# A change to a kernel

A Trainium2 kernel in Tile. Each change is traced through the code before it is run; then its result is given, and at the end why.

## The inputs

From the reference program:

~~~python
D_MODEL = 1024
BATCH = 1
SEQ = 1024
DEPTH = 2
DEC_BATCH = 8
DEC_SEQ = 1
PAST_LEN = 8192
PAGE_SIZE = 128
N_META = 16
EPS = 1e-6
GLA_HEADS = 4
GLA_DK = 64
GLA_DV = 128
GLA_RANK = 16
GLA_TAU = 16.0
GLA_CHUNK = 64
GLA_K = GLA_HEADS * GLA_DK
GLA_V = GLA_HEADS * GLA_DV
S5_GROUPS = 32
S5_H = 16
S5_P = 64
S5_W = S5_GROUPS * S5_H
IN0 = 2 * GLA_K + 2 * GLA_V + GLA_RANK + S5_W
SPLIT0 = [GLA_K, 2 * GLA_K, 2 * GLA_K + GLA_V, 2 * GLA_K + 2 * GLA_V, 2 * GLA_K + 2 * GLA_V + GLA_RANK]
RNN_W = 1536
RNN_BLOCKS = 16
RNN_BW = RNN_W // RNN_BLOCKS
RNN_C = 8.0
RNN_CONV = 4
D_FF = 2816
FFN_CONV = 3
kernel_name = 'hybrid_gla_s5_rglru_convffn_step'
~~~

The reference program's inputs, by name, type and shape:

~~~text
x_prompt: float32 [1, 1024, 1024]
x_sample: float32 [8, 1, 1024]
state_gla: float32 [8, 4, 64, 128]
state_s5_re: float32 [8, 32, 64]
state_s5_im: float32 [8, 32, 64]
state_rglru: float32 [8, 1536]
cache_rglru_conv: float32 [8, 3, 1536]
cache_ffn_conv: float32 [2, 8, 2, 2816]
meta_tokens: float32 [16, 1024]
norm_mix_0: float32 [1024]
w_in_0: float32 [1024, 2064]
w_alpha_0: float32 [16, 256]
b_alpha_0: float32 [256]
gla_norm_0: float32 [4, 128]
s5_lam_re: float32 [32, 64]
s5_lam_im: float32 [32, 64]
s5_log_dt: float32 [32]
s5_b_re: float32 [32, 64, 16]
s5_b_im: float32 [32, 64, 16]
s5_c_re: float32 [32, 16, 64]
s5_c_im: float32 [32, 16, 64]
s5_d: float32 [32, 16]
s5_w_glu: float32 [512, 512]
s5_b_glu: float32 [512]
w_out_0: float32 [1024, 1024]
norm_mix_1: float32 [1024]
w_in_1: float32 [1024, 3072]
rnn_conv_w: float32 [4, 1536]
rnn_conv_b: float32 [1536]
rnn_w_a: float32 [16, 96, 96]
rnn_b_a: float32 [16, 96]
rnn_w_x: float32 [16, 96, 96]
rnn_b_x: float32 [16, 96]
rnn_lam: float32 [1536]
w_out_1: float32 [1536, 1024]
norm_ffn: float32 [2, 1024]
ffn_w_up: float32 [2, 1024, 5632]
ffn_conv_w: float32 [2, 3, 2816]
ffn_conv_b: float32 [2, 2816]
ffn_w_down: float32 [2, 2816, 1024]
norm_final: float32 [1024]
~~~

## The kernel

This version passes the check below. Parts that the changes do not touch are left out, as marked.

~~~python
import math
from contextlib import ExitStack
from itertools import chain
import concourse.bass as bass
import concourse.tile as tile
from concourse import mybir
from concourse._compat import with_exitstack
F32 = mybir.dt.float32
F32R = mybir.dt.float32r
I32 = mybir.dt.int32
ACTF = mybir.ActivationFunctionType
ALU = mybir.AluOpType
# ... lines 13 to 20 stand in the diff
FCH = [(0, 384), (384, 384), (768, 280)]
HALF = 524
LEV = (64, 32, 16, 8, 4, 2, 1)
NFF = 22
NRN = 12
# ... lines 26 to 29 left out
CV_BA = CV_RC + 5 * NRN
CV_BX = CV_BA + NRN
# ... lines 32 to 35 left out
def hybrid_step_kernel(ctx: ExitStack, tc: tile.TileContext, a: dict):
    nc = tc.nc
    V, A, P, PE = nc.vector, nc.scalar, nc.gpsimd, nc.tensor
    def tt(o, x, y, op, eng=None):
        return (eng or V).tensor_tensor(out=o, in0=x, in1=y, op=op)
    def stt(o, x, s, y, op0, op1):
        V.scalar_tensor_tensor(out=o, in0=x, scalar=s, in1=y, op0=op0, op1=op1)
    def ts(o, x, s1, o1, s2=None, o2=None):
        if s2 is None:
            V.tensor_scalar(out=o, in0=x, scalar1=s1, scalar2=None, op0=o1)
        else:
            V.tensor_scalar(out=o, in0=x, scalar1=s1, scalar2=s2, op0=o1, op1=o2)
    cst = ctx.enter_context(tc.tile_pool(name="cst", bufs=1))
    tp = ctx.enter_context(tc.tile_pool(name="tp", bufs=2))
    wp = ctx.enter_context(tc.tile_pool(name="wp", bufs=3))
    ps = ctx.enter_context(tc.tile_pool(name="ps", bufs=8, space=PSUM))
    dr = ctx.enter_context(tc.tile_pool(name="dr", bufs=1, space=DRAM))
    def bank():
        return ps.tile([128, 512], F32, name="bank", bufs=4)
    CV = cst.tile([128, NCV], F32, name="CV")
    A.dma_start(out=CV, in_=a["cv"])
    ones = cst.tile([128, 128], F32, name="ones")
# ... lines 58 to 63 stand in the diff
    ts(hbg, CV[:, CV_BGLU:CV_BGLU + 4], 0.5, MUL)
    ID = cst.tile([128, 128], F32, name="ID")
    A.dma_start(out=ID, in_=a["ident"])
# ... lines 67 to 69 left out
        A.copy(out=h, in_=x)
        tt(l, x, h.bitcast(F32), SUB)
    def split_gain(h, l, x, gain):
        A.activation(out=h, in_=x, func=ACTF.Copy, scale=CV[:, gain:gain + 1])
        stt(l, x, CV[:, gain:gain + 1], h.bitcast(F32), MUL, SUB)
    early_w = [False]
    def load_w(src, n=1024, pool=None):
        h = (pool or wp).tile([128, 1024], F32R, name="whi")
        l = (pool or wp).tile([128, 1024], F32R, name="wlo")
        for c in range(0, n, 512):
            m = min(512, n - c)
            r = wp.tile([128, 512], F32, name="wraw")
            nc.sync.dma_start(out=r[:, :m], in_=src[:, c:c + m])
            with tc.high_priority() if early_w[0] else ExitStack():
                split(h[:, c:c + m], l[:, c:c + m], r[:, :m])
        return h, l
    def mm3(out, ws, xs, first=True, last=True):
        n = len(ws)
        for i, ((wh, wl), (xh, xl)) in enumerate(zip(ws, xs)):
            PE.matmul(out=out, lhsT=wh, rhs=xh, start=first and i == 0, stop=False)
            PE.matmul(out=out, lhsT=wh, rhs=xl, start=False, stop=False)
            PE.matmul(out=out, lhsT=wl, rhs=xh, start=False, stop=last and i == n - 1)
# ... lines 92 to 94 left out
    def cols(hl, c0, n):
        return [(h[:, c0:c0 + n], l[:, c0:c0 + n]) for h, l in hl]
# ... lines 97 to 110 left out
        A.activation(out=out, in_=p[:, :n], func=ACTF.Sqrt, bias=eps, scale=1.0 / 1024)
        V.reciprocal(out=out, in_=out)
# ... lines 113 to 122 left out
    qk = q0.enter_context(tc.tile_pool(name="qk", bufs=1))
    RB = qk.tile([128, T], F32, name="RB")
    RT = cst.tile([128, 9], F32, name="RT")
    evs = ExitStack()
    ev = evs.enter_context(tc.tile_pool(name="ev", bufs=2))
    s5 = ExitStack()
    s5p = s5.enter_context(tc.tile_pool(name="s5", bufs=1, side="right"))
    def s4(shape, nm, tag=None):
        return s5p.tile(shape, F32, name=nm, tag=tag or nm, bufs=3 if tag == "t4" else 1)
    def s5_consts():
# ... lines 133 to 135 left out
        SM = sml("sm", (128, 3, 32))
        A.dma_start(out=SM, in_=a["s5sm"])
        lr, li, ldt = SM[:, 0], SM[:, 1], SM[:, 2]
# ... lines 139 to 188 left out
        for lo, hi, by in ((2, 3, 1), (3, 5, 2), (5, 9, 4)):
# ... lines 190 to 197 left out
        V.reciprocal(out=den, in_=den)
        ts(nr, PWr[:, :, 1], 1.0, SUB)
        ni = PWi[:, :, 1]
        tt(ta, nr, lr, MUL)
# ... lines 202 to 204 left out
        tt(ta, ni, lr, MUL)
# ... lines 206 to 208 left out
        Fr = s5p.tile([128, 32, 8], F32, name="s5Fr", tag="s5f1")
        Fi = s5p.tile([128, 32, 8], F32, name="s5Fi", tag="s5f2")
        cm(Fr, Fi, PWr[:, :, 0:8], PWi[:, :, 0:8], fr.unsqueeze(2).to_broadcast([128, 32, 8]),
# ... lines 212 to 223 stand in the diff
        ts(d["P1"][hi], PWi[hi], -1.0, MUL)
        ts(d["P2"][lo], PWi[lo], -1.0, MUL)
        ts(d["P2"][hi], PWr[hi], -1.0, MUL)
        A1, U8, R8 = sml("A1", (128, 3, 16)), sml("U8", (128, 2, 16)), sml("R8", (128, 16))
        for par, rows in ((0, lo), (1, hi)):
            for src, dst in ((PWr[:, :, 1], A1[:, 0]), (PWi[:, :, 1], A1[:, 1]), (cs, U8[:, 0]), (sn, U8[:, 1]), (mag, R8)):
                V.tensor_copy(out=dst[rows], in_=src[rows].rearrange("p (i two) -> p i two", two=2)[:, :, par])
        ts(A1[:, 2], A1[:, 1], -1.0, MUL)
        d["A1"], d["U8"], d["R8"], d["cm"] = A1, U8, R8, cm
        d["D16"] = s5p.tile([16, 32], F32, name="s5D16")
        A.dma_start(out=d["D16"], in_=a["s5d"])
# ... lines 235 to 238 left out
        for _ in range(3):
# ... lines 240 to 265 left out
    NG, NI = 8, 4
    def s5_tables(bi, d):
        g0 = bi * NG
        CA = s5p.tile([128, NG, 9, 16], F32, name="s5CA", bufs=2)
        G = s5p.tile([128, NG, 128], F32, name="s5G")
        TT = s5p.tile([128, NG, 128], F32, name="s5TT", bufs=2)
# ... lines 272 to 276 left out
        for q in range(NG // 4):
            gs, ls = g0 + 4 * q, 4 * q
# ... lines 279 to 293 left out
            p = ps.tile([128, 4, 128], F32, name="p", tag="aux", bufs=4)
            for j in range(4):
                PE.transpose(out=p[:, j], in_=E[:, j].rearrange("p d h -> p (d h)"), identity=ID)
            A.copy(out=G[:, ls:ls + 4, 0:128], in_=p)
            p = ps.tile([128, 4, 128], F32, name="p", tag="aux", bufs=4)
            for j in range(4):
                PE.matmul(out=p[:16, j], lhsT=E[:, j, 7], rhs=CA[:, ls + j, 0:8].rearrange("p d h -> p (d h)"),
# ... lines 301 to 303 left out
            tt(dd16, ID[:16, :16].unsqueeze(1).to_broadcast([16, 4, 16]),
# ... lines 305 to 311 stand in the diff
        CA, G, TT = tabs
        g0, i0 = bi * NG, bi * NI
        U = ev.tile([128, NG, 146], F32, name="s5U", tag="uf", bufs=3)
        P.memset(U[:, :, 0:8], 0.0)
# ... lines 316 to 323 stand in the diff
            for par in range(2):
                p = ps.tile([128, 2, 146], F32, name="p", tag="aux", bufs=4)
                for jj in range(m):
                    lg = 2 * (j + jj) + par
                    PE.matmul(out=p[:, jj, 0:138], lhsT=G[:, lg, 0:128], rhs=U[:, lg, 0:138], start=True, stop=True)
                for ri in range(2):
                    A.copy(out=VR[par * 64:par * 64 + 64, ri, j:j + m], in_=p[ri * 64:ri * 64 + 64, :m, 0:138])
        sl = slice(i0, i0 + NI)
# ... lines 332 to 338 left out
        def wb(ri):
# ... lines 340 to 353 left out
        for ri in range(2):
            for i in range(NI):
                V.tensor_tensor_scan(out=ZB[:, ri, i], data0=d["R8"][:, i0 + i:i0 + i + 1].to_broadcast([128, NC]),
# ... lines 357 to 363 stand in the diff
        tt(XR[:, 2, 1], XR[:, 0, 0], A1[:, 1, sl].unsqueeze(2).to_broadcast([128, NI, 8]), MUL)
        tt(XR[:, 1], XR[:, 1], XR[:, 2], ADD)
        tt(SO[:, :, :, 0:8], XR[:, 1], VR[:, :, :, 0:8], ADD)
# ... lines 367 to 369 left out
        XP = s5p.tile([128, NG, 138], F32, name="s5XP")
# ... lines 371 to 380 left out
    def s5_out(bi, tabs, st):
        CA, G, TT = tabs
        U, XP = st
# ... lines 384 to 394 left out
    def x_load(i):
        xv = a["xT"].rearrange("(k p) t -> p k t", p=128)
        c0, n = NCH[i]
        for k in range(0, 8, 2):
            if i * 4 + k // 2 == len(XS):
                for j, tag in enumerate(("s5WC", "s5WS")):
# ... lines 401 to 408 left out
                xc = s5p.tile([128, 2, 352], F32, name="xc", tag=tag, bufs=2 if tag in ("s5CA", "s5TT") else 1)
# ... lines 410 to 416 stand in the diff
            split_gain(HL[k][0][:, c0:c0 + n], HL[k][1][:, c0:c0 + n], xc[:, :n], CV_G0 + k)
            sumsq_step(acc, xc[:, :n], n, k == 0)
        return acc
    def proj(idx, cb):
        w = load_w(a["w0f"][idx])
        for c0, n in NCH:
            p = bank()
            mm3(p[:, :n], kslices(w), cols(HL, c0, n))
# ... lines 425 to 431 stand in the diff
            ws.append(load_w(a["w0f"][ft]))
# ... lines 433 to 442 left out
        for c0, n in NCH:
# ... lines 444 to 450 stand in the diff
                if first and i == 1:
                    rinv_from(acc, n, RB[:, c0:c0 + n])
            for uf, p in zip(ufs, pp):
                cb(uf, c0, n, p)
        for ft, uf in zip(fts, ufs):
# ... lines 456 to 462 stand in the diff
            tt(z, p[:, :n], RB[:, c0:c0 + n], MUL)
# ... lines 464 to 468 left out
    def token_scales():
        for i in range(9):
            n = min(128, T - i * 128)
            p = bank()
# ... lines 473 to 489 stand in the diff
        w = wp.tile([128, 8, 32], F32R, name="whi")
        split(w[:, :, 0:16], w[:, :, 16:32], r)
        for c0, n in NCH:
            p = bank()
            for k in range(8):
                for i in range(2):
# ... lines 496 to 508 stand in the diff
            wv += [(h[:, k * 256:k * 256 + 256], l[:, k * 256:k * 256 + 256]) for k in range(4)]
        for i in range(9):
            n = min(128, T - i * 128)
            p = bank()
            mm3(p[:n, :256], cols(HL, i * 128, n), wv)
# ... lines 514 to 539 stand in the diff
    WA = gp.tile([32, 256], F32, name="WA")
    for i in range(2):
        A.dma_start(out=WA[16 * i:16 * i + 16], in_=a["w_alpha"])
    MK = gp.tile([128, 7, 64], I32, name="MK")
    A.dma_start(out=MK, in_=a["masks"])
    O2 = gp.tile([128, 2], F32, name="O2")
# ... lines 546 to 552 stand in the diff
        for c0, n in NCH:
            p = ps.tile([128, 512], F32, name="p", tag="aux", bufs=4)
            PE.matmul(out=p[:, :n], lhsT=WA[:, t * 128:(t + 1) * 128], rhs=LRT[0][:, c0:c0 + n], start=True, stop=True)
            ts(B[:, t, c0:c0 + n], p[:, :n], bal, ADD, 0.0, ALU.min)
            A.activation(out=ZL[t][:, c0:c0 + n], in_=p[:, :n], func=ACTF.Abs, bias=bal)
    for t in range(2):
        A.activation(out=ZL[t], in_=ZL[t], func=ACTF.Exp, scale=-1.0)
    for t in range(2):
        A.activation(out=ZL[t], in_=ZL[t], func=ACTF.Ln, bias=1.0)
        tt(B[:, t], B[:, t], ZL[t], SUB)
        for t0, n in [(0, 16)] + [(16 + 128 * i, 128) for i in range(8)]:
            V.tensor_tensor_scan(out=B[:, t, t0:t0 + n], data0=B[:, t, t0:t0 + n], data1=B[:, t, t0:t0 + n],
                                 initial=0.0, op0=ADD, op1=ALU.bypass)
    A.activation(out=EAS, in_=B[:, :, TP:], func=ACTF.Exp, scale=1.0 / 16)
# ... lines 567 to 569 left out
    def half_split(h, l, x):
# ... lines 571 to 577 stand in the diff
            wg += [[(h[:, (m * 4 + k) * 128:(m * 4 + k + 1) * 128], l[:, (m * 4 + k) * 128:(m * 4 + k + 1) * 128])
                    for k in range(4)] for m in range(2)]
        n = 276
# ... lines 581 to 587 stand in the diff
                nc.sync.dma_start(out=yc[k].rearrange("p (t c) -> p t c", t=2), in_=ys[k][t0:t0 + 2].rearrange("t p c -> p t c"))
                split(*yhl[k], yc[k])
            for m in range(4):
                p = bank()
                mm3(p[:, :n], wg[m], yhl)
# ... lines 593 to 597 left out
                hv = h[:, :TP].rearrange("p (c t) -> p t c", t=8)[:, t0:t0 + 2]
# ... lines 599 to 603 left out
    def norm(items, n):
        k = len(items)
        ss = gp.tile([128, 4, 4], F32, name="ss", bufs=2)
        for j, (o, _) in enumerate(items):
# ... lines 608 to 611 left out
        A.activation(out=sk, in_=sk, func=ACTF.Sqrt, scale=4.0 / 128, bias=eps4[:n])
        V.reciprocal(out=sk, in_=sk)
        for j, (o, t0) in enumerate(items):
# ... lines 615 to 619 left out
            for h in range(4):
                nc.sync.dma_start(out=gt_[:, h, :n], in_=gdr[h][:, t0:t0 + n])
                stt(gt_[:, h, :n], pt[:, h, :n], CV[:, CV_GN + h:CV_GN + h + 1], gt_[:, h, :n], MUL, MUL)
                split(mix[h][0][:, t0:t0 + n], mix[h][1][:, t0:t0 + n], gt_[:, h, :n])
    def new_o(po, n):
        o = gp.tile([128, 4, 128], F32, name="oc", bufs=4)
        A.copy(out=o[:n], in_=po[:n])
        return o
    def new_qb(pool, tag, bufs):
        qz = pool.tile([128, 2, 2, 256], F32, name="qz", tag=tag, bufs=bufs)
        P.memset(qz[0:64, 1], 0.0)
# ... lines 631 to 637 stand in the diff
        PD = gp.tile([128, 2, n], F32, name="PD", tag="lv", bufs=3)
        tt(PD, q, k, MUL)
        pd = ps.tile([128, 4, 4], F32, name="p", tag="aux", bufs=4)
# ... lines 641 to 644 left out
        V.tensor_copy(out=dg[:C, :nch], in_=pd[:C, :nch])
# ... lines 646 to 648 left out
        for h in LEV:
# ... lines 650 to 656 stand in the diff
            lvv, bb, qv = bv(lv), bv(b), bv(q)
# ... lines 658 to 661 left out
            for par in range(2):
                rows = slice(par * 64, par * 64 + 64)
                tt(qz[rows, par, :, :n // 2].rearrange("p t (c x) -> p t c x", x=h), lvv[rows, :, :, h:], qv[rows, :, :, h:], MUL)
# ... lines 665 to 675 left out
            for i, pa in enumerate(pas):
# ... lines 677 to 682 left out
                else:
                    mk = MK[:C, LEV.index(h), :H].rearrange("p (c x) -> p c x", x=h)
                    V.copy_predicated(out=to[:, :, :C].rearrange("p a (c x) -> p a c x", x=2 * h)[:, :, :, h:],
                                      mask=mk.unsqueeze(1).to_broadcast([C, 4 * cs, C // (2 * h), h]),
                                      data=pv.rearrange("p a (c x) -> p a c x", x=h))
        yield
# ... lines 689 to 695 stand in the diff
            bl = B[:, :, t0 + c * C + C - 1:t0 + c * C + C]
            vt = gp.tile([128, 512], F32, name="vt", bufs=3)
            nc.sync.dma_start(out=vt[:C], in_=vdr[sl])
# ... lines 699 to 726 left out
            for hp in range(2):
                for par in range(2):
                    rows = slice(par * 64, par * 64 + 64)
                    e_ = slice(par * 128, par * 128 + 128)
                    if first:
                        V.tensor_copy(out=S[rows, hp, e_], in_=pS[rows, hp, e_])
                    else:
                        stt(S[rows, hp, e_], S[rows, hp, e_], ebl[rows, hp], pS[rows, hp, e_], MUL, ADD)
            done.append((new_o(po, C), t0 + c * C))
            if group is not done and len(done) == group:
                norm(done, C)
# ... lines 738 to 744 stand in the diff
        for par in range(2):
            P.tensor_copy(out=qs[par * 64:par * 64 + 64, par, :, :, 0], in_=Q[par * 64:par * 64 + 64, :, TP:])
        for hp in range(2):
            for s0 in (0, 4):
                SS = gp.tile([128, 4, 128], F32, name="SS", tag="vt", bufs=3)
                nc.sync.dma_start(out=SS, in_=a["st0"][:, hp, s0:s0 + 4])
                VB = gp.tile([128, 4, 128], F32, name="VB", tag="vt", bufs=3)
                for par in range(2):
                    hd = 2 * hp + par
                    nc.sync.dma_start(out=VB[par * 64:par * 64 + 64],
                                      in_=vdr[TP + s0:TP + s0 + 4, hd * 128:hd * 128 + 128].unsqueeze(0).to_broadcast([64, 4, 128]))
# ... lines 756 to 766 left out
    def weave(*gens):
        gens = list(gens)
        while gens:
            for g in list(gens):
                if next(g, gens) is gens:
                    gens.remove(g)
    def steps(f, args):
        for x in args:
            f(x)
# ... lines 776 to 782 stand in the diff
                wh, wl = load_w(a["w_out0"][1, m // 2])
            w = kslices((wh[:, m % 2 * 512:], wl[:, m % 2 * 512:]), 4)
            for c0, n in NCH:
                p = bank()
                mm3(p[:, :n], w, cols(mix[4:], c0, n))
                with tc.high_priority():
# ... lines 789 to 791 left out
    def take(g, n):
        for _ in range(n):
            next(g)
            yield
    at0, at1 = new_att(), new_att()
# ... lines 797 to 804 stand in the diff
    norm(head, 16)
    qz = new_qb(qk, "RB", 1)
    with ExitStack() as es:
        weave(levels(528, 4, 128, at1, qz), glu(es.enter_context(tc.tile_pool(name="yp", bufs=1))))
    es = ExitStack()
    wo = wout_s5(es.enter_context(tc.tile_pool(name="wst", bufs=2)))
    weave(apply(16, 4, 128, at0, 4), take(wo, 3))
    gla_samples()
    weave(apply(528, 4, 128, at1, 2), wo)
# ... lines 814 to 818 left out
    xp = ctx.enter_context(tc.tile_pool(name="xp", bufs=1, side="right"))
    X = [xp.tile([128, T], F32, name=f"X{k}") for k in range(8)]
    LATE = 2
    class Next:
# ... lines 823 to 827 left out
        def finish(self, before=None):
            while self.late and (before is None or self.late[0][0] <= before):
                _, c0, n = self.late.pop(0)
                rinv_from(self.acc[c0], n, self.RB[:, c0:c0 + n])
        def step(self, m, c0, n):
            self.n_ += 1
            self.finish(self.n_ - LATE)
            x = X[m][:, c0:c0 + n]
            split_gain(self.HL[m][0][:, c0:c0 + n], self.HL[m][1][:, c0:c0 + n], x, self.gain + m)
            if m == 0:
                self.acc[c0] = tp.tile([128, 352], F32, name="acc", bufs=3)
# ... lines 839 to 845 stand in the diff
            nc.sync.dma_start(out=X[m][:, c0:c0 + n], in_=xdr[m][:, c0:c0 + n])
        if m % 2 == 0:
            wh, wl = load_w(a["w_out0"][0, m // 2])
        w = kslices((wh[:, m % 2 * 512:], wl[:, m % 2 * 512:]), 4)
        for c0, n in NCH:
            p = bank()
            mm3(p[:, :n], w, cols(mix[:4], c0, n))
            tt(X[m][:, c0:c0 + n], X[m][:, c0:c0 + n], p[:, :n], ADD)
            nx.step(m, c0, n)
    l0.close()
    def ffn(layer, nx, final):
        HL, RB = nx.HL, nx.RB
        with ExitStack() as es:
# ... lines 859 to 867 left out
            def wb(j):
                return wv[:, j].unsqueeze(2).to_broadcast([128, NFF, 8])
            pt = fp.tile([128, NFF, 8], F32, name="pt", bufs=1)
            tt(pre, FC[:, :, 0], wb(0), MUL, P)
            tt(pre, pre, wb(3), ADD, P)
            tt(pt, FC[:, :, 1], wb(1), MUL, P)
            tt(pre, pre, pt, ADD, P)
            P.tensor_copy(out=FC[:, :, 0], in_=FC[:, :, 1])
            def up(idx, cb):
                w = load_w(a["w_up"][layer, idx])
# ... lines 878 to 889 stand in the diff
                stt(C[:, :TP], R[:, 0:TP], cw(0, t), C[:, :TP], MUL, ADD)
# ... lines 891 to 897 left out
                def cb(c0, n, p):
                    s = slice(c0, c0 + n)
# ... lines 900 to 903 left out
            def down(ts_, hs, last):
                ws = [load_w(a["w_dn"][layer, t], pool=(fx, None, wx, None)[i] if last else None) for i, t in enumerate(ts_)]
# ... lines 906 to 909 left out
                nxt = Next(CV_G1) if last and not final else None
# ... lines 911 to 926 left out
            fx = es.enter_context(tc.tile_pool(name=f"fx{layer}", bufs=1))
# ... lines 928 to 932 left out
            hs = [hidden(t) for t in ts_]
            fs.close()
            wx = es.enter_context(tc.tile_pool(name=f"wx{layer}", bufs=1))
# ... lines 936 to 942 left out
        for c0, n, p in fdone:
# ... lines 944 to 956 left out
    def final_step(m, c0, n, fx, add):
        x = X[m][:, c0:c0 + n]
        end = c0 == FCH[-1][0]
# ... lines 960 to 970 left out
        else:
            sumsq_step(facc[c0], x, n, m == 0, fx, 384, V if end else P)
# ... lines 973 to 977 left out
        if m == 7:
            with tc.issue_after(add.ins):
# ... lines 980 to 988 stand in the diff
        rp = es.enter_context(tc.tile_pool(name="rp", bufs=1))
        HL, RB = nx.HL, nx.RB
        RC = rp.tile([128, NRN, 3, 8], F32, name="RC")
        A.dma_start(out=RC, in_=a["rcache"])
        H0 = rp.tile([128, NRN, 8], F32, name="H0")
        A.dma_start(out=H0, in_=a["rstate"])
        rwv = CV[:, CV_RC:CV_RC + 5 * NRN].rearrange("p (j t) -> p j t", j=5)
        pre = rp.tile([128, NRN, 8], F32, name="rpre")
        pt = rp.tile([128, NRN, 8], F32, name="rpt")
# ... lines 998 to 1021 left out
        A.activation(out=e1, in_=r_, func=ACTF.Tanh, scale=0.5)
        ts(e2, e1, -1.0, MUL, 1.0, ADD)
        V.reciprocal(out=e2, in_=e2)
# ... lines 1025 to 1028 left out
        V.tensor_copy(out=ni_, in_=n_)
        tt(e1, e1, ni_.bitcast(F32), MUL)
        ts(e2, e1, 2.0, ADD)
        V.reciprocal(out=e2, in_=e2)
# ... lines 1033 to 1035 left out
        for c in (11, 9, 7, 5, 3, 1):
            tt(pz, pz, z2, MUL)
            ts(pz, pz, 1.0 / c, ADD)
        tt(pz, pz, z, MUL)
        ts(z, lam, -1.0, MUL, 0.0, ALU.max)
        stt(z, pz, 2.0, z, MUL, ADD)
        ts(spn, z, -4.0, MUL)
        ts(sp2, z, 2.0, MUL)
        hba = rp.tile([128, 2 * NRN + 8], F32, name="hba")
        ts(hba, CV[:, CV_BA:CV_BA + 2 * NRN + 8], 0.5, MUL)
        tails = rp.tile([128, NRN, 3], F32, name="tails")
        P.memset(tails, 0.0)
# ... lines 1048 to 1054 stand in the diff
            x3 = rp.tile([96, HALF], F32, name="rx3")
            for j in range(3):
                t = 3 * G + j
                w = load_w(a["w_in1"][t])
                R = rp.tile([128, 3 + HALF], F32, name="rR", bufs=2)
                P.tensor_copy(out=R[:, 0:3], in_=tails[:, t])
# ... lines 1061 to 1067 stand in the diff
                    P.tensor_copy(out=tails[:, t], in_=R[:, HALF:HALF + 3])
                else:
# ... lines 1070 to 1076 left out
                if half == 1:
# ... lines 1078 to 1082 left out
                xcs.append(xc)
                xhl.append((xh, xl))
            xh = rp.tile([96, HALF], F32R, name="rxh", bufs=4)
            xl = rp.tile([96, HALF], F32R, name="rxl", bufs=4)
# ... lines 1087 to 1093 stand in the diff
            igs = [rp.tile([128, HALF], F32, name="rig", bufs=3) for _ in range(3)]
            avs = []
            for b in (3, 0, 1, 2):
                for gi, (o, base) in enumerate(((rs, CV_BA), (igs, CV_BX))):
                    z = slice((gi * 4 + b) * 96, (gi * 4 + b) * 96 + 96)
                    if b < 3:
                        to, c = o[b], base - CV_BA + 3 * G + b
                    else:
                        to, c = rp.tile([96, HALF], F32, name="rg3", bufs=2), 2 * NRN + gi * 4 + G
                    for c0, n in HCH:
# ... lines 1104 to 1110 left out
            for j in range(3):
                t = 3 * G + j
                av = rp.tile([128, HALF], F32, name="ra", bufs=3)
                A.activation(out=av, in_=rs[j], func=ACTF.Exp, scale=spn[:, t:t + 1], bias=spn[:, t:t + 1])
                avs.append(av)
            for j in range(3):
                t = 3 * G + j
                last = A.activation(out=rs[j], in_=rs[j], func=ACTF.Tanh, scale=sp2[:, t:t + 1], bias=sp2[:, t:t + 1])
# ... lines 1119 to 1125 stand in the diff
                stt(r, av, 1.0, r, ADD, MUL)
                stt(ig, ig, 0.5, r, MUL, MUL)
                V.tensor_tensor_scan(out=r[:, :npr], data0=av[:, :npr], data1=ig[:, :npr],
                                     initial=hprev[:, t:t + 1], op0=MUL, op1=ADD)
                if half == 0:
                    V.tensor_copy(out=hprev[:, t:t + 1], in_=r[:, HALF - 1:HALF])
                else:
# ... lines 1133 to 1145 stand in the diff
                    mm3(p[:, :n], kslices(w), cols(HL, h0 + c0, n))
# ... lines 1147 to 1168 stand in the diff
                    for c0, n in HCH:
                        p = bank()
                        mm3(p[:, :n], [(wh[:, z], wl[:, z]) for z in sl_], cols(yhl, c0, n))
                        xx = X[m][:, h0 + c0:h0 + c0 + n]
                        with tc.high_priority():
                            tt(xx, xx, p[:, :n], ADD)
                        if G == 3 and half == 1:
                            nxt.step(m, h0 + c0, n)
        nxt = Next(CV_GF1, nx)
        early = [(m, c0, n) for m in range(8) for c0, n in HCH]
        steps_ = [(half, G) for half in range(2) for G in range(4)]
        prev = None
        for i, (half, G) in enumerate(steps_):
# ... lines 1182 to 1206 stand in the diff
    import concourse.bacc as _bacc
    from concourse.bass_utils import run_bass_kernel_spmd as _run
# ... lines 1209 to 1231 left out
    d["w_in1"] = tiles(np.concatenate([w1[:, 1536:][:, rp], w1[:, :1536][:, rp]], 1))
# ... lines 1233 to 1302 left out
    return tuple(np.ascontiguousarray(x) for x in res)
~~~

## The check

Each version is built for the chip and then run in the instruction-level simulator with its race detector on. The run must end, and the outputs must be finite and agree with the reference within bounds. A version can fail by a data race, a semaphore race, a deadlock, NaN or inf, wrong values, a read of memory that it has not written, or a refusal by the build. The simulator fills memory that was never written with NaN and refuses most reads of bytes that still belong to an earlier tile. Tile gives a tile its slot at its first write; tiles of one tag take their slots in the order in which the code first writes them, while other ready work may be reordered; a deadlock over slots is found when the kernel is built. The race detector takes semaphore waits and drains, with what follows from them, as order. Queue order serves between TensorE's matmuls and transposes, except in the row-tile case below; on another engine it does not order a compute instruction's write after an earlier compute instruction's read, whatever the distance. It also counts as data races, when nothing orders them, two engines on one PSUM bank and 32-partition quadrant, reads included; two matmuls from different row tiles of one tiling mode into one bank and quadrant; and two Pool instructions in which different Q7 cores both read or both write the same 16 partitions, the cores being counted from each operand's start partition. A wait on an engine's compute instruction covers its earlier compute instructions. Most reads of SBUF or PSUM bytes last written under another tensor's name are refused, padding included.

## Change 1, to the kernel above

~~~diff
--- before.py
+++ after.py
@@ -13,8 +13,6 @@
 MUL, ADD, SUB = ALU.mult, ALU.add, ALU.subtract
 PSUM = bass.MemoryType.PSUM
 DRAM = bass.MemoryType.DRAM
-def mark(label, tc):
-    pass
 T = 1048
 TP = 1040
 NCH = [(0, 352), (352, 352), (704, 344)]
@@ -58,6 +56,8 @@
     P.memset(ones, 1.0)
     eps = cst.tile([128, 1], F32, name="eps")
     P.memset(eps, 1e-6)
+    warm = cst.tile([128, 1], F32, name="warm")
+    A.square(out=warm, in_=eps)
     eps4 = cst.tile([128, 1], F32, name="eps4")
     P.memset(eps4, 4e-6)
     hbg = cst.tile([128, 4], F32, name="hbg")
@@ -212,12 +212,10 @@
            fi.unsqueeze(2).to_broadcast([128, 32, 8]), t1, t2)
         d["Q1"], d["Q2"] = sml("Q1", (128, 32, 8)), sml("Q2", (128, 32, 8))
         lo, hi = slice(0, 64), slice(64, 128)
-        for dd in range(8):
-            o = (slice(None), slice(None), 7 - dd)
-            V.tensor_copy(out=d["Q1"][lo][o], in_=Fr[lo, :, dd])
-            V.tensor_copy(out=d["Q1"][hi][o], in_=Fi[hi, :, dd])
-            ts(d["Q2"][lo][o], Fi[lo, :, dd], -1.0, MUL)
-            V.tensor_copy(out=d["Q2"][hi][o], in_=Fr[hi, :, dd])
+        V.tensor_copy(out=d["Q1"][lo], in_=Fr[lo, :, ::-1])
+        V.tensor_copy(out=d["Q1"][hi], in_=Fi[hi, :, ::-1])
+        ts(d["Q2"][lo], Fi[lo, :, ::-1], -1.0, MUL)
+        V.tensor_copy(out=d["Q2"][hi], in_=Fr[hi, :, ::-1])
         d["P1"] = s5p.tile([128, 32, 9], F32, name="s5P1", tag="s5f1")
         d["P2"] = s5p.tile([128, 32, 9], F32, name="s5P2", tag="s5f2")
         V.tensor_copy(out=d["P1"][lo], in_=PWr[lo])
@@ -305,7 +303,7 @@
                d["D16"][:, gs:gs + 4].unsqueeze(2).to_broadcast([16, 4, 16]), MUL)
             tt(KT[:, :, 0], KT[:, :, 0], dd16, ADD)
             for tau in range(8):
-                (nc.sync if tau % 2 else A).dma_start(out=TT[tau * 16:tau * 16 + 16, ls:ls + 4, tau * 16:128],
+                nc.sync.dma_start(out=TT[tau * 16:tau * 16 + 16, ls:ls + 4, tau * 16:128],
                             in_=KT[:, :, 0:8 - tau].rearrange("p g d h -> p g (d h)"))
         return CA, G, TT
     def s5_states(bi, d, tabs):
@@ -316,8 +314,8 @@
         P.memset(U[:, :, 138:146], 0.0)
         nc.sync.dma_start(out=U[:, :, 8:138], in_=us[bi].rearrange("t (h g) c -> (t h) g c", g=NG))
         uxv = usx[bi].rearrange("(h g) s -> h g s", g=NG)
-        A.dma_start(out=U[112:128, :, 0:8], in_=uxv)
-        A.dma_start(out=U[0:16, :, 138:146], in_=uxv)
+        nc.sync.dma_start(out=U[112:128, :, 0:8], in_=uxv)
+        nc.sync.dma_start(out=U[0:16, :, 138:146], in_=uxv)
         VR = s5p.tile([128, 2, NI, 138], F32, name="s5VR")
         for j in range(0, NI, 2):
             m = 2
@@ -357,7 +355,7 @@
                                      data1=ZA[:, ri, i], initial=0.0, op0=MUL, op1=ADD)
         SO = s5p.tile([128, 2, NI, 9], F32, name="s5SO", bufs=2)
         XR = s5p.tile([128, 3, 2, NI, 8], F32, name="s5XR")
-        A.dma_start(out=XR[:, 0], in_=a["s5xr"][:, :, sl])
+        nc.sync.dma_start(out=XR[:, 0], in_=a["s5xr"][:, :, sl])
         A1 = d["A1"]
         tt(XR[:, 1], XR[:, 0], A1[:, 0, sl].unsqueeze(1).unsqueeze(3).to_broadcast([128, 2, NI, 8]), MUL)
         tt(XR[:, 2, 0], XR[:, 0, 1], A1[:, 2, sl].unsqueeze(2).to_broadcast([128, NI, 8]), MUL)
@@ -410,7 +408,6 @@
             nc.sync.dma_start(out=xc[:, :, :n], in_=xv[:, k:k + 2, c0:c0 + n])
             staged[c0, k], staged[c0, k + 1] = xc[:, 0], xc[:, 1]
     def x_chunk(c0, n):
-        mark(f"x{c0}", tc)
         acc = tp.tile([128, 352], F32, name="acc", bufs=3)
         for k in range(8):
             xc = staged[c0, k]
@@ -425,7 +422,6 @@
             with tc.high_priority():
                 cb(c0, n, p)
     def u_tiles(fts, first=False):
-        mark(f"u{fts[0]}", tc)
         ufs = [ev.tile([128, T], F32, name="uf", bufs=3) for _ in fts]
         ws = []
         for i, ft in enumerate(fts):
@@ -444,7 +440,6 @@
             if first:
                 acc = x_chunk(c0, n)
             pp = []
-            mark(f"u{fts[0]}", tc)
             for i, w in enumerate(ws):
                 pp.append(bank())
                 mm3(pp[-1][:, :n], kslices(w), cols(HL, c0, n))
@@ -456,7 +451,6 @@
             nc.sync.dma_start(out=us[ft].rearrange("t p c -> p t c"), in_=uf[:, :TP].rearrange("p (t c) -> p t c", t=8))
             A.dma_start(out=usx[ft], in_=uf[:, TP:])
     def g_tile(t):
-        mark(f"g{t}", tc)
         gt = ev.tile([128, T], F32, name="gt", tag="uf", bufs=3)
         def cbg(c0, n, p):
             z = gt[:, c0:c0 + n]
@@ -473,17 +467,13 @@
             PE.transpose(out=p[:n, :128], in_=RB[:, i * 128:i * 128 + n], identity=ID)
             A.copy(out=RT[:n, i:i + 1], in_=p[:n, 0:1])
     def tables(b):
-        mark(f"s5tab{b}", tc)
         return s5_tables(b, sd)
     def states(b, tabs):
-        mark(f"s5st{b}", tc)
         return s5_states(b, sd, tabs)
     def s5out(b, tabs, st):
-        mark(f"s5out{b}", tc)
         s5_out(b, tabs, st)
     LRT = []
     def lr_tile(_):
-        mark("lr", tc)
         LRT.append(ev.tile([32, T], F32, name="LR", tag="uf", bufs=3))
         r = wp.tile([128, 8, 16], F32, name="wraw")
         A.dma_start(out=r, in_=a["w_lr"])
@@ -496,13 +486,10 @@
                     PE.matmul(out=p[:32, :n], lhsT=w[:, k], rhs=HL[k][i][:, c0:c0 + n], start=k + i == 0, stop=k + i == 8)
             tt(LRT[0][:, c0:c0 + n], p[:32, :n], RB[:32, c0:c0 + n], MUL)
     def k_tile(t):
-        mark("k", tc)
         proj(4 + t, lambda c0, n, p: tt(K[:, t, c0:c0 + n], p[:, :n], RB[:, c0:c0 + n], MUL))
     def q_tile(t):
-        mark("q", tc)
         proj(6 + t, lambda c0, n, p: stt(Q[:, t, c0:c0 + n], p[:, :n], 0.125, RB[:, c0:c0 + n], MUL, MUL))
     def v_tile(j):
-        mark("v", tc)
         wv = []
         for q in range(2):
             h, l = load_w(a["w0v"][:, j, q])
@@ -514,26 +501,32 @@
             vt = tp.tile([128, 256], F32, name="vo", tag="sq", bufs=2)
             A.activation(out=vt[:n], in_=p[:n, :256], func=ACTF.Copy, scale=RT[:n, i:i + 1])
             nc.sync.dma_start(out=vdr[i * 128:i * 128 + n, j * 256:j * 256 + 256], in_=vt[:n])
-    mark("s5const", tc)
     sd = s5_consts()
     u_tiles((0, 1, 2), True)
     Q = qk.tile([128, 2, T], F32, name="Q")
     K = qk.tile([128, 2, T], F32, name="K")
-    mark("s5ph", tc)
     s5_phases(sd)
     t0 = tables(0)
     s0 = states(0, t0)
     u_tiles((3,))
-    for b, fill in enumerate((((k_tile, 0), (k_tile, 1)), ((q_tile, 0), (q_tile, 1)), ((lr_tile, 0), (v_tile, 0)), ())):
+    fills = (((k_tile, 0), (k_tile, 1), (q_tile, 0)), ((q_tile, 1),), ((lr_tile, 0), (v_tile, 0)), ())
+    for b, fill in enumerate(fills):
+        fill = list(fill)
+        def f(n=9):
+            while fill and n:
+                g, z = fill.pop(0)
+                g(z)
+                n -= 1
         if b == 2:
             token_scales()
+        if b == 0:
+            f(3)
+        s5out(b, t0, s0)
         if b < 3:
             t1 = tables(b + 1)
-        s5out(b, t0, s0)
         if b < 3:
             s0, t0 = states(b + 1, t1), t1
-        for f, z in fill:
-            f(z)
+        f()
     s5.close()
     gl = ExitStack()
     gp = gl.enter_context(tc.tile_pool(name="gp", bufs=1, side="right"))
@@ -546,7 +539,6 @@
     A.dma_start(out=O2, in_=a["ones2"])
     B = gp.tile([128, 2, T], F32, name="B")
     EAS = gp.tile([128, 2, 8], F32, name="EAS")
-    mark("alpha", tc)
     ZL = [gp.tile([128, T], F32, name="ZL", tag="lv", bufs=3) for _ in range(2)]
     for t in range(2):
         bal = CV[:, CV_BAL + t:CV_BAL + t + 1]
@@ -571,7 +563,6 @@
         A.activation(out=h, in_=x, func=ACTF.Copy, scale=0.5)
         stt(l, x, 0.5, h.bitcast(F32), MUL, SUB)
     def glu(yp):
-        mark("glu", tc)
         wg = []
         for j in range(2):
             h, l = load_w(a["w_glu"][j])
@@ -581,7 +572,6 @@
         for t0 in range(0, 8, 2):
             if t0:
                 yield
-            mark("glu", tc)
             yc = [yp.tile([128, n], F32, name=f"yc{k}") for k in range(4)]
             yhl = [(yp.tile([128, n], F32R, name=f"yh{k}"), yp.tile([128, n], F32R, name=f"yl{k}")) for k in range(4)]
             for k in range(4):
@@ -631,7 +621,6 @@
         P.memset(qz[64:128, 0], 0.0)
         return qz
     def levels(t0, nch, C, att, qz):
-        mark(f"lev{t0}", tc)
         n = nch * C
         sl = slice(t0, t0 + n)
         q, k, b = Q[:, :, sl], K[:, :, sl], B[:, :, sl]
@@ -650,7 +639,6 @@
             if 2 * h > C:
                 continue
             yield
-            mark(f"lev{t0}", tc)
             lv = gp.tile([128, 2, n], F32, name="lv", tag="lv", bufs=3)
             def bv(z):
                 return z.rearrange("p t (c x) -> p t c x", x=2 * h)
@@ -689,7 +677,6 @@
     def apply(t0, nch, C, att, group):
         done = group if isinstance(group, list) else []
         for c in range(nch):
-            mark(f"app{t0}", tc)
             first = t0 == 0 and c == 0
             sl = slice(t0 + c * C, t0 + c * C + C)
             q, k, b = Q[:, :, sl], K[:, :, sl], B[:, :, sl]
@@ -738,7 +725,6 @@
                 done = []
             yield
     def gla_samples():
-        mark("glas", tc)
         po = ps.tile([128, 4, 128], F32, name="p", tag="aux", bufs=4)
         qs = gp.tile([128, 2, 2, 8, 9], F32, name="qs", tag="kt", bufs=2)
         P.memset(qs, 0.0)
@@ -776,7 +762,6 @@
             yield
     def wout_s5(wst):
         for m in range(8):
-            mark("wout0s", tc)
             xs_ = wst.tile([128, T], F32, name="xs")
             nc.sync.dma_start(out=xs_, in_=a["xT"][m * 128:(m + 1) * 128])
             if m % 2 == 0:
@@ -797,8 +782,8 @@
     at2 = gp.tile([128, 1, 4, 128], F32, name="at2", tag="vt", bufs=3)
     qz = new_qb(ev, "uf", 3)
     head = []
-    weave(levels(0, 1, 16, at2, qz), steps(v_tile, (1,)))
-    weave(levels(16, 4, 128, at0, qz), chain(steps(g_tile, (0,)), apply(0, 1, 16, at2, head), steps(g_tile, (1, 2, 3))))
+    weave(steps(v_tile, (1,)), levels(0, 1, 16, at2, qz))
+    weave(levels(16, 4, 128, at0, qz), chain(steps(g_tile, (0,)), apply(0, 1, 16, at2, head), steps(g_tile, (1,)), iter((0,)), steps(g_tile, (2,)), iter((0,)), steps(g_tile, (3,))))
     evs.close()
     for k in range(8):
         mix[k] = new_hl(hl0, k)
@@ -839,7 +824,6 @@
             sumsq_step(self.acc[c0], x, n, m == 0)
             if m == 7:
                 self.late.append((self.n_, c0, n))
-    mark("wout0", tc)
     nx = Next(CV_GF0)
     for m in range(8):
         for c0, n in NCH if m == 0 else [(0, T)]:
@@ -878,12 +862,14 @@
                 for c0, n in NCH:
                     p = bank()
                     mm3(p[:, :n], kslices(w), cols(HL, c0, n))
-                    nx.finish()
+                    if c0:
+                        nx.finish()
                     cb(c0, n, p)
             def hidden(t):
                 R = fq.tile([128, 2 + T], F32, name="R")
                 P.memset(R[:, 0:2], 0.0)
                 up(t, lambda c0, n, p: tt(R[:, 2 + c0:2 + c0 + n], p[:, :n], RB[:, c0:c0 + n], MUL))
+                early_w[0] = False
                 C = fp.tile([128, T], F32, name="C")
                 A.activation(out=C[:, :TP], in_=R[:, 2:2 + TP], func=ACTF.Identity, scale=cw(2, t), bias=cw(3, t))
                 stt(C[:, :TP], R[:, 1:1 + TP], cw(1, t), C[:, :TP], MUL, ADD)
@@ -980,9 +966,7 @@
                 for _ in facc[8]:
                     pass
             fdone[:] = [(c0, n, facc[-1] if end else None)]
-    mark("ffn0", tc)
     nx = ffn(0, nx, False)
-    mark("L1", tc)
     HCH = [(0, 262), (262, 262)]
     early_w[0] = True
     with ExitStack() as es:
@@ -1048,7 +1032,6 @@
         hprev = rp.tile([128, NRN], F32, name="hprev")
         V.memset(hprev, 0.0)
         def xr(half, G):
-            mark(f"L1xr{half}{G}", tc)
             h0 = half * HALF
             npr = min(HALF, TP - h0)
             xcs, xhl = [], []
@@ -1061,7 +1044,8 @@
                 for c0, n in HCH:
                     p = bank()
                     mm3(p[:, :n], kslices(w), cols(HL, h0 + c0, n))
-                    nx.finish()
+                    if j:
+                        nx.finish()
                     with tc.high_priority():
                         tt(R[:, 3 + c0:3 + c0 + n], p[:, :n], RB[:, h0 + c0:h0 + c0 + n], MUL)
                 if half == 0:
@@ -1087,7 +1071,6 @@
             split(xh, xl, x3)
             return xcs, xhl + [(xh, xl)]
         def gates(half, G, xcs, xhl, w):
-            mark(f"L1rg{half}{G}", tc)
             npr = min(HALF, TP - half * HALF)
             wh, wl = w
             rs = [rp.tile([128, HALF], F32, name="rh", bufs=3) for _ in range(3)]
@@ -1119,7 +1102,7 @@
             with tc.issue_after(last.ins):
                 for r in rs:
                     last = A.activation(out=r, in_=r, func=ACTF.Sqrt)
-            for j in range(3):
+            def rec(j):
                 t = 3 * G + j
                 r, ig, av = rs[j], igs[j], avs[j]
                 stt(ig, ig, 1.0, xcs[j], ADD, MUL)
@@ -1133,13 +1116,15 @@
                     tt(r[:, npr:], av[:, npr:], H0[:, t], MUL)
                     tt(r[:, npr:], r[:, npr:], ig[:, npr:], ADD)
                     V.tensor_copy(out=hout[:, t], in_=r[:, npr - 1:])
-            return rs, last
+                return r
+            if (half, G) == steps_[-1]:
+                return rec, last
+            hs = [rec(j) for j in range(3)]
+            return hs.__getitem__, last
         def gelu_branch(half, G, ws):
-            mark(f"L1gm{half}{G}", tc)
             h0 = half * HALF
             ggs = []
-            for j in range(3):
-                w = ws[j]
+            for w in ws:
                 gg = rp.tile([128, HALF], F32, name="rgg", bufs=3)
                 for c0, n in HCH:
                     p = bank()
@@ -1147,22 +1132,38 @@
                     tt(gg[:, c0:c0 + n], p[:, :n], RB[:, h0 + c0:h0 + c0 + n], MUL)
                 ggs.append(gg)
             return ggs
-        def joined(hs, last, ggs):
+        def joined(rec, last, ggs):
             yhl = []
             with tc.issue_after(last.ins):
                 for gg in ggs:
                     A.activation(out=gg, in_=gg, func=ACTF.Gelu_apprx_tanh)
-            for h, gg in zip(hs, ggs):
-                tt(gg, gg, h, MUL)
+            for j, gg in enumerate(ggs):
+                tt(gg, gg, rec(j), MUL)
                 yh = rp.tile([128, HALF], F32R, name="ryh", tag="rig", bufs=3)
                 yl = rp.tile([128, HALF], F32R, name="ryl", tag="ra", bufs=3)
                 split(yh, yl, gg)
                 yhl.append((yh, yl))
             return yhl
         def out(half, G, yhl):
-            mark(f"L1out{half}{G}", tc)
             h0 = half * HALF
-            for mq in range(4):
+            end = (half, G) == steps_[-1]
+            if end:
+                gr = []
+                ws = [load_w(a["w_out1"][G, mq], n=768) for mq in range(2)]
+                for k in range(3):
+                    for i in range(8):
+                        m, (c0, n) = i // 2, HCH[i % 2]
+                        if k == 0:
+                            gr.append(bank() if i < 4 else ps.tile([128, 512], F32, name="p", tag="aux", bufs=4))
+                        z = slice(k * 256 + m % 2 * 128, k * 256 + m % 2 * 128 + 128)
+                        mm3(gr[i][:, :n], [tuple(w[:, z] for w in ws[m // 2])], cols([yhl[k]], c0, n), k == 0, k == 2)
+                for i in range(8):
+                    m, (c0, n) = i // 2, HCH[i % 2]
+                    xx = X[m][:, h0 + c0:h0 + c0 + n]
+                    with tc.high_priority():
+                        tt(xx, xx, gr[i][:, :n], ADD)
+                    nxt.step(m, h0 + c0, n)
+            for mq in range(2 if end else 0, 4):
                 wh, wl = load_w(a["w_out1"][G, mq], n=768)
                 for m in (2 * mq, 2 * mq + 1):
                     sl_ = [slice(k * 256 + m % 2 * 128, k * 256 + m % 2 * 128 + 128) for k in range(3)]
@@ -1182,25 +1183,23 @@
             xcs, xhl = xr(half, G)
             if prev:
                 out(*steps_[i - 1], prev)
+            early_b = 2 if i == 0 else 0
+            ggs = gelu_branch(half, G, [load_w(a["w_in1"][NRN + 3 * G + j]) for j in range(early_b)])
             wg = load_w(a["w_rg"][G], n=768)
-            wb = [load_w(a["w_in1"][NRN + 3 * G + j]) for j in range(3)]
-            if i == 0:
-                ggs = gelu_branch(half, G, wb)
-            hs, last = gates(half, G, xcs, xhl, wg)
-            if i:
-                ggs = gelu_branch(half, G, wb)
-            prev = joined(hs, last, ggs)
-            if half and G:
-                for _ in range(6):
-                    if early:
-                        nxt.step(*early.pop(0))
+            wb = [load_w(a["w_in1"][NRN + 3 * G + j]) for j in range(early_b, 3)]
+            rec, last = gates(half, G, xcs, xhl, wg)
+            ggs += gelu_branch(half, G, wb)
+            prev = joined(rec, last, ggs)
+            if half and G < 3:
+                with tc.issue_after(last.ins):
+                    for _ in range(6):
+                        if early:
+                            nxt.step(*early.pop(0))
         out(*steps_[-1], prev)
         nc.sync.dma_start(out=a["o_rcp"], in_=rcp)
         nc.sync.dma_start(out=a["o_rcs"], in_=RC)
         nc.sync.dma_start(out=a["o_h"], in_=hout)
     nx = nxt
-    mark("ffn1", tc)
-    early_w[0] = False
     ffn(1, nx, True)
 def kernel(**inputs):
     import numpy as np
~~~

### Trace

1. Hunks in order.
- `mark` and its calls go; they emit nothing.
- `warm`: new [128,1] `cst` tile, written by ScalarE from `eps`.
- Q1/Q2: 32 copies become four with `::-1` on the innermost dim.
- TT, U and XR DMAs move to the sync queue.
- The fill loop runs `s5out(b)` before `tables(b+1)`; k0, k1 and q0 precede `s5out(0)`.
- Both `weave` calls change order or spacing (tags `uf`, `vt`).
- `up` calls `nx.finish()` only for `c0`; `xr` only for `j`.
- `early_w` is cleared in `hidden`.
- `gates` returns `rec`, deferred on the last step (tags `rh`, `rig`, `ra`).
- `gelu_branch` takes a list; two weights go early at i = 0.
- `out` on the last step opens eight PSUM groups.
- Early `nxt.step` moves to G 0..2 of half 1, under `issue_after`.

2. Is any name `mark` left? Every printed call is deleted with the definition. Left-out lines are stated to be untouched, so no printed line shows a survivor.

3. `A.square(out=warm, in_=eps)` reads what `P.memset(eps, 1e-6)` wrote; Tile adds the wait. Nothing reads `warm`. An SBUF-to-SBUF ScalarE op is legal, and the growth is one small tile.

4. Reversal. Old: output index `7 - dd` from `Fr[lo, :, dd]`; dd=0 goes to 7, dd=3 to 4, dd=7 to 0. New: output k takes element 7-k, so 7 gets 0 and 0 gets 7. Same values. Partitions stay in dim 0 with lo to lo and hi to hi; the later step is -1 element, starting at 7, inside the row. The Trainium skill's VectorE page counts step ±1 among access forms. Source and destination are different tiles, so the two-port overlap hazard is absent. Whether the slice syntax is accepted is not printed; no printed line refuses it.

5. DMAs on sync. `U[112:128, :, 0:8]` still follows `P.memset(U[:, :, 0:8], 0.0)` and `U[0:16, :, 138:146]` its own memset. The completion waits come from Tile, not from the queue, so changing the queue removes no order. No cast or accumulate is involved.

6. Fill loop. b=0: `f(3)` pops k0, k1, q0; s5out(0); tables(1); states(1); `f()` finds nothing. b=1: s5out, tables(2), states(2), q1. b=2: token_scales, s5out, tables(3), states(3), lr, v0. b=3: s5out(3). Is anything read before its producer? s5out(b) uses t0, s0 from the previous trip; v0 needs RT, filled at b=2. `us[b+1]` comes from earlier `u_tiles`. CA and TT with bufs=2 now overlap less. In `uf`, LR still comes after U3 and lives to alpha, as code order had it.

7. Weaves. `iter((0,))` yields 0, which is not `gens`, so `next(g, gens) is gens` is false and the trip is idle. levels(16) yields for h = 64..1 and once more, 8; the chain has 7. apply(0) runs after levels(0) has completely ended, so at2 is ready. In `uf`, qz holds one slot and the gt tiles rotate in the other two. No cycle.

8. `if c0` in `up`: is RB[0:352] ready for the first `cb`? For ffn(0), wout0 steps are m-major: m=7 enters late at n_=22, 23, 24. Step 24 first calls `finish(22)`, closing chunk 0. Chunks 352 and 704 wait for c0=352, where finish precedes `cb`. For ffn(1), the early chunks reach m=7 at n_=15 and 16; steps 17 and 18 in the last `out` finish (0,262) and (262,262). RB[0:524] covers 0:352. The halves at n_=31 and 32 are finished at c0=352, before RB[352:704] is read. Closed for both.

9. `if j` in `xr`: at (0,0), j=0 reads RB[0:262] and RB[262:524] before any finish there. Which chunks are late depends on `down`'s step order, in lines 906 to 909, left out. HCH cannot be used by ffn(0), as it is assigned after that call. If the steps run chunk by chunk over NCH, m=7 falls at 8, 16, 24; step 10 closes chunk 0, step 18 chunk 352, and only 704 is late, which half 0 does not read. If m-major, RB[352:524] would be unfinished. Visible evidence: `final_step` replaces `fdone[:]` with one entry at m==7 and has `end = c0 == FCH[-1][0]`, which suits chunk-outer order. That does not prove it for the non-final layer. The point remains the main uncertainty; j=1 finishes everything before later uses.

10. `early_w`: ffn(0) clears an already false flag; L1 sets it; the first `hidden` of ffn(1) clears it after `up`. It only changes priority of splits.

11. Weights at i=0: wb0, wb1, wg fill three `whi` slots; wb2 takes the slot of wb0, already consumed by its gelu matmuls. For i>0: wg, wb0, wb1, then wb2 waits for wg, which gates releases without needing wb2. ggs order is 0, 1, then 2, with three `rgg` slots.

12. Deferred `rec`, step (1,3). The `rig` tag holds igs[0..2]; yh0 is fourth and is written after rec(0), whose last read of ig is `tt(r[:, npr:], r[:, npr:], ig[:, npr:], ADD)`. av[0] is likewise last read in rec(0), before yl0. rec(1) still finds igs[1] and avs[1] in their own slots. rec(2) follows the same. On other steps `hs` is built at once and `__getitem__` returns the tile.

13. Last `out`. gr[0..3] use `bank`, gr[4..7] `aux`: eight 2 KiB banks, one group each. k=0 gives start, k=2 stop; each `first_mm` clears only its own bank. i=0: m=0, columns 0:128 at k=0; i=5: m=2, ws[1], columns 0:128; i=7, k=2: m=3, 640:768 of 768. These match `sl_`. Could step 17's `rinv_from` starve for PSUM? Its tile is requested after gr[0]'s add; if its tag is aux, it needs gr[4]'s add, which depends on neither rinv nor acc. A slot frees either way. acc: acc[524] takes the third slot, and acc[786] the one freed by step 17's finish. m 4..7 follow normally.

14. Early steps at i=4, 5, 6: 6+6+4 = 16. X[:, 0:524] is final after `out(0,3)`, called earlier in i=4. Half-0 readers of HL and RB precede in code, so if buffers are shared, Tile orders the rewrite. `issue_after(last.ins)` points back to an earlier Sqrt, so no cycle arises.

15. Weighing: no printed line gives a certain fault. The riskiest new access is RB[262:524] at j=0 of the first `xr`, resting on `self.finish(self.n_ - LATE)` and an unseen step order; if that order were m-major, stale or unwritten RB would follow. Second is the reversed slice in the builder. The forecast is a pass.

Verdict before the run: it passes the check (chance of passing: 77 in 100).

### Result

The version passed the check.

## Why change 1 passed

A near version read memory that it had not written, or went out of bounds:

~~~text
RuntimeError: Attempt to read data for sbuf tensor RT_131 (id: 30) accessed memory that's uninitialized
~~~

From that version to this one (the hunks that bear on the fault; 24 others are left out):

~~~diff
--- before.py
+++ after.py
@@ -517,15 +502,13 @@
             A.activation(out=vt[:n], in_=p[:n, :256], func=ACTF.Copy, scale=RT[:n, i:i + 1])
             nc.sync.dma_start(out=vdr[i * 128:i * 128 + n, j * 256:j * 256 + 256], in_=vt[:n])
-    mark("s5const", tc)
     sd = s5_consts()
     u_tiles((0, 1, 2), True)
     Q = qk.tile([128, 2, T], F32, name="Q")
     K = qk.tile([128, 2, T], F32, name="K")
-    mark("s5ph", tc)
     s5_phases(sd)
     t0 = tables(0)
     s0 = states(0, t0)
     u_tiles((3,))
-    fills = (((k_tile, 0), (k_tile, 1), (q_tile, 0), (q_tile, 1),), ((lr_tile, 0), (v_tile, 0),), (), ())
+    fills = (((k_tile, 0), (k_tile, 1), (q_tile, 0)), ((q_tile, 1),), ((lr_tile, 0), (v_tile, 0)), ())
     for b, fill in enumerate(fills):
         fill = list(fill)
@@ -537,4 +520,6 @@
         if b == 2:
             token_scales()
+        if b == 0:
+            f(3)
         s5out(b, t0, s0)
         if b < 3:
~~~

RT is written in one place, `A.copy(out=RT[:n, i:i + 1], in_=p[:n, 0:1])` in `token_scales`, which runs only under `if b == 2:`. `v_tile` reads it through `scale=RT[:n, i:i + 1]`. Tile can wait only for a writer that stands earlier in the code, so the trip that holds `(v_tile, 0)` decides the case.

The near version put `((lr_tile, 0), (v_tile, 0),)` at index 1. Each trip makes its own `fill` list, so v0 was issued in trip 1, a trip before RT had any writer. The message names RT and uninitialised memory; the reader is likely v0's activation, as the message does not name the instruction.

This version has `((q_tile, 1),), ((lr_tile, 0), (v_tile, 0))`. Trip 2 calls `token_scales()` first, then s5out(2), tables(3), states(3), and only then `f()`, which pops lr and v0. The nine copies fill one RT column per token block, with the same `n` that v0 reads. The second `v_tile`, in the weave, comes later still. `f(3)` in trip 0 pops only k0, k1 and q0, which read RB and not RT. The rule comes from the code's order and the stated check on unwritten memory.

On a chip. No chip run of this version is shown, and a pass in the simulator leaves that open.

The trace in hindsight. Step 6 decided it: "v0 needs RT, filled at b=2", with `token_scales` placed ahead of lr and v0 in that trip. Step 15 ranked RB in the first `xr` as the riskiest access, while the near version's run broke on RT, which step 6 had already closed. Step 9 rested on left-out lines in `down`, and step 13 on the unseen tag in `rinv_from`. The result settles, for the simulator, that RB is written before the j=0 reads, that the builder accepts `::-1`, and that the eight open groups do not deadlock over slots. It does not print which step order `down` uses, but by step 9 it rules out m-major.

To carry over. When work is moved between trips of a loop, check that each moved call still stands after the trip-conditional call that first writes what it reads, here `token_scales()` under `if b == 2:` before `v_tile`.
